# A change to a kernel

A Trainium2 kernel in raw Bass. Each change is traced through the code before it is run; then its result is given, and at the end why.

## The inputs

From the reference program:

~~~python
D_MODEL = 2048
BATCH = 1
SEQ = 256
DEPTH = 2
PLE_DIM = 256
N_BRANCH = 3
BRANCH_W = D_MODEL // 2
W_A = BRANCH_W
S5_GROUP = 16
S5_GROUPS = W_A // S5_GROUP
S5_STATE = 64
S5_DT_MIN = 0.001
S5_DT_MAX = 0.1
W_B = BRANCH_W
HY_ORDER = 2
HY_EMB = 33
HY_FF = 64
HY_DECAY_TARGET = 0.01
HY_FAST_DECAY = 0.3
HY_SLOW_DECAY = 1.5
MLA_HEADS = BRANCH_W // 128
MLA_NOPE = 128
MLA_ROPE = 64
MLA_V = 128
MLA_Q_LORA = D_MODEL // 4
MLA_KV_LORA = D_MODEL // 4
W_C = MLA_HEADS * MLA_V
ROPE_BASE = 10000.0
Q_BLOCK = 128
LN_EPS = 1e-5
RMS_EPS = 1e-6
DEEPNORM_ALPHA = (2 * DEPTH) ** 0.25
DEEPNORM_BETA = (8 * DEPTH) ** -0.25
SPLIT_SIZES = (W_A, W_A, 3 * W_B, W_B, MLA_Q_LORA, MLA_KV_LORA, MLA_ROPE, W_C,
               N_BRANCH * D_MODEL, D_MODEL)
N_IN = sum(SPLIT_SIZES)
kernel_name = "hybrid_s5_hyena_mla_deepnorm_encoder"
~~~

The reference program's inputs, by name, type and shape:

~~~text
x: float32 [1, 256, 2048]
p: float32 [2, 1, 256, 256]
positions: int32 [1, 256]
w_in: float32 [2, 2048, 16448]
s5_lambda_re: float32 [2, 2, 64, 64]
s5_lambda_im: float32 [2, 2, 64, 64]
s5_log_dt: float32 [2, 2, 64]
s5_b_re: float32 [2, 2, 64, 64, 16]
s5_b_im: float32 [2, 2, 64, 64, 16]
s5_c_re: float32 [2, 2, 64, 16, 64]
s5_c_im: float32 [2, 2, 64, 16, 64]
s5_d: float32 [2, 1024]
s5_w_glu: float32 [2, 1024, 1024]
s5_b_glu: float32 [2, 1024]
hy_conv_w: float32 [2, 3, 3072]
hy_conv_b: float32 [2, 3072]
hy_w1: float32 [2, 33, 64]
hy_b1: float32 [2, 64]
hy_w2: float32 [2, 64, 64]
hy_b2: float32 [2, 64]
hy_freq: float32 [2, 2, 64]
hy_w3: float32 [2, 64, 4096]
hy_b3: float32 [2, 4096]
hy_bias: float32 [2, 2, 1024]
mla_q_norm: float32 [2, 512]
mla_w_uq: float32 [2, 512, 1536]
mla_kv_norm: float32 [2, 512]
mla_w_ukv: float32 [2, 512, 2048]
w_lift: float32 [2, 3, 1024, 2048]
w_out: float32 [2, 2048, 2048]
w_ple: float32 [2, 256, 2048]
ln_g: float32 [2, 2048]
ln_b: float32 [2, 2048]
~~~

## The kernel

This version passes the check below. Parts that the changes do not touch are left out, as marked.

~~~python
import math
from contextlib import ExitStack
import numpy as np
import concourse.bass as bass
from concourse import mybir
F32 = mybir.dt.float32
F32R = mybir.dt.float32r
I32 = mybir.dt.int32
ALU = mybir.AluOpType
ACT = mybir.ActivationFunctionType
AX = mybir.AxisListType.X
P = 128
T = 256
# ... lines 14 to 16 left out
W = 1024
WT = W // P
HEADS = 8
LORA_T = 4
# ... lines 21 to 25 left out
CW = 512
STEP = 4
HOPS = T // STEP
SEG = HOPS + 2
RING = 4
BLOCKS = 184
# ... lines 32 to 34 left out
QUARTER = BLK // 4
HALVES = 2 * BLOCKS
# ... lines 37 to 43 left out
PI_3 = TWO_PI - PI_1 - PI_2
PI_LOW = 3.1415925
LN2_1 = 0.693359375
LN2_2 = math.log(2) - LN2_1
# ... lines 48 to 67 stand in the diff
FILLS = {
# ... lines 69 to 75 stand in the diff
    "ple":  [5, 5, 8, 8, 2, 2, 2, 2],
# ... lines 77 to 83 stand in the diff
def nth(layer, stage, bank, n):
    before = sum(FILLS[s][bank] for s in STAGES[:STAGES.index(stage)])
    return layer * PER_LAYER[bank] + (before + 1) + n
def read_out(layer, stage, bank, n):
    return nth(layer, stage, bank, n) + 1
def columns(*parts):
    at, out = 0, {}
    for name, n in parts:
# ... lines 92 to 94 left out
LP, LP_N = columns(("lam_re", COLS), ("lam_im", COLS), ("log_dt", COLS), ("d", WT), ("b_glu", WT),
                   ("conv_w0", 24), ("conv_w1", 24), ("conv_w2", 24), ("conv_b", 24), ("hy_bias", 16),
                   ("q_norm", 4), ("kv_norm", 4),
# ... lines 98 to 101 left out
    def __init__(self, eng, sem, layer, per_layer, first=0):
        self.eng, self.sem, self.base, self.n, self.per = eng, sem, layer * per_layer + first, 0, per_layer
    def did(self, ins):
        ins.then_inc(self.sem, 1)
        self.n += 1
    def wait(self, back=0):
        self.eng.wait_ge(self.sem, self.base + (self.n - back))
# ... lines 109 to 118 left out
def trunk(nc, x, blocks, lp, ln, bc, w1, w2, b3, decay, feats, pT, pos, angles, consts, out):
    with ExitStack() as ctx:
        def sb(name, cols, parts=P, dt=F32):
# ... lines 122 to 127 left out
        WH, WL = sb("WH", BLK, dt=F32R), sb("WL", BLK, dt=F32R)
# ... lines 129 to 141 left out
        def parts(name, at, n):
            return nc.alloc_sbuf_tensor_at(name, [P, n * T], F32R, offset=arena_at + at * T * 4)[:]
        def group(buf, i):
            return buf[:, i * 4 * T:(i + 1) * 4 * T]
        def split(ap, n):
            return ap.rearrange("p (n w) -> p n w", n=n)
        def con(name):
            return CON[:, CP[name][0]:CP[name][1]]
        def par(name, j=0):
            return PAR[:, LP[name][0] + j:LP[name][0] + j + 1]
        slots = [ring[:, s * HALF:(s + 1) * HALF] for s in range(RING)]
        wh = [WH[:, q * QUARTER:(q + 1) * QUARTER] for q in range(4)]
        wl = [WL[:, q * QUARTER:(q + 1) * QUARTER] for q in range(4)]
# ... lines 155 to 159 left out
        PROJ = area(1, 64)
        PROJt = split(PROJ, 64)
# ... lines 162 to 166 left out
        SP = area(85, 5)[:, 0:16 * SEG]
        TH, R4, RR = (area(85, 5)[:, 16 * SEG + i * COLS:16 * SEG + (i + 1) * COLS] for i in range(3))
        E, ET, F, M = area(90, 8), area(98, 4), area(102, 10), area(112, 2)
# ... lines 170 to 178 left out
        YAH, YAL, SIG = parts("YAH", 73, 8), parts("YAL", 81, 8), area(89, 8)
        SQ = area(121, 8)
        RS = area(113, 2)
        PR = area(71, 2)
        ROT = area(65, 4)
# ... lines 184 to 189 stand in the diff
        HH, ED, W3S, B3 = area(81, 8), area(89, 8), area(121, 8), area(41, 2)
        FRE, FIM = area(97, 8), area(105, 8)
        YIM, DEC = area(113, 8), area(113, 4)
# ... lines 193 to 196 left out
        YCH, YCL, YBH, YBL = parts("YCH", 73, 8), parts("YCL", 51, 8), parts("YBH", 105, 8), parts("YBL", 113, 8)
        MIX, PLE = area(25, 16), area(65, 16)
        PLEt = split(PLE, DT)
        GA = split(area(65, 4), 2)
        PTI = area(45, 2)
        MIXH, MIXL = parts("MIXH", 90, 16), parts("MIXL", 106, 16)
# ... lines 203 to 211 left out
        bank = [ctx.enter_context(nc.psum_tensor(f"bank{b}", [P, CW], F32)) for b in range(8)]
        w_loaded = [sem(f"w_loaded{s}") for s in range(RING)]
        w_used = [sem(f"w_used{s}") for s in range(RING)]
        wh_ready = [sem(f"wh_ready{q}") for q in range(4)]
        parts_used = [sem(f"parts_used{q}") for q in range(4)]
# ... lines 217 to 237 left out
        sq_ready, latent_ready, qk_ready = sem("sq_ready"), sem("latent_ready"), sem("qk_ready")
# ... lines 239 to 251 left out
        def load_number(layer, block_, turn=0, per=0):
            if block_ == NEXT:
                return layer * (BLOCKS // 2) + (BLOCKS // 2 + 1)
            return layer * (BLOCKS // 2) + (block_ // 2 + 1) + turn * (per // 2)
# ... lines 256 to 269 stand in the diff
            s = slot(block_, q // 2)
            return slots[s][:, q % 2 * QUARTER:(q % 2 + 1) * QUARTER]
        def make_wh(act, half, layer, *which):
            act.wait_ge(w_loaded[slot(which[0], half)], load_number(layer, *which) * 16)
# ... lines 274 to 279 stand in the diff
                                    ALU.subtract).then_inc(w_used[slot(which[0], q // 2)], 1)
        def make_wl(eng, vec, layer, *which, halves=(0, 1)):
            for half in halves:
                for q in (2 * half, 2 * half + 1):
                    eng.wait_ge(wh_ready[q], split_number(layer, *which))
                    vec.tensor_tensor(wl[q], raw(which[0], q), wh[q].bitcast(F32),
                                      ALU.subtract).then_inc(w_used[slot(which[0], half)], 1)
        @block.sync
        def _(sp):
            flat = blocks.rearrange("l b h p n -> (l b h) p n")
            for s in (0, 1):
                sp.dma_start(slots[s], flat[s]).then_inc(w_loaded[s], 16)
            for i in range(GROUPS):
                sp.dma_start(group(RES, i), group(x, i)).then_inc(x_loaded[i], 16)
            for s in (2, 3):
                sp.dma_start(slots[s], flat[s]).then_inc(w_loaded[s], 16)
            with sp.Fori(1, DEPTH * HALVES // RING) as turn:
                for s in range(RING):
                    sp.wait_ge(w_used[s], turn * 2)
                    sp.dma_start(slots[s], flat[turn * RING + s]).then_inc(w_loaded[s], 16)
            for s in range(2):
                sp.wait_ge(w_used[s], DEPTH * HALVES // RING * 2)
                sp.dma_start(slots[s], flat[s]).then_inc(w_loaded[s], 16)
# ... lines 303 to 308 left out
        def _(pool):
# ... lines 310 to 316 left out
            with pool.Fori(0, DEPTH) as layer:
# ... lines 318 to 321 left out
                for m in range(WT):
# ... lines 323 to 327 left out
                    for t in range(STEP):
                        pool.dma_start(split(U4[32 * t:32 * t + 32, m * T:(m + 1) * T], PAIRS), by_step[t]).then_inc(u4_loaded, 16)
                with pool.Fori(0, WT) as ct:
# ... lines 331 to 335 left out
                    for q in range(PAIRS):
                        for g_ in range(2):
                            rows = slice(32 * q + 16 * g_, 32 * q + 16 * g_ + 16)
                            pool.dma_start(split(U4[rows, bass.ds(ct * T, T)], STEP), by_group[q, g_]).then_inc(y_loaded, 16)
# ... lines 340 to 343 left out
                for c in range(CHUNKS):
# ... lines 345 to 351 left out
                    if c == 0:
                        pool.wait_ge(psum_full[5], nth(layer, "mla", 5, 8))
# ... lines 354 to 362 left out
        def round_phase(dve, st, src, k, r, last=None):
# ... lines 364 to 375 left out
        def _(dve):
# ... lines 377 to 417 left out
            for i in range(GROUPS):
                dve.wait_ge(xh_ready, i + 1)
                v.tensor_tensor(group(XL, i), group(RES, i), group(XH, i).bitcast(F32), ALU.subtract).then_inc(xl_ready, 1)
# ... lines 421 to 425 left out
            with dve.Fori(0, DEPTH) as layer:
# ... lines 427 to 429 left out
                free = lambda ins, b: ins.then_inc(psum_free[b], 1)
# ... lines 431 to 469 left out
                st.did(v.tensor_tensor(S[6], S[6], S[7], ALU.subtract)); st.wait()
# ... lines 471 to 482 left out
                st.did(v.tensor_tensor(lr[2], PA[:, 0:COLS], PB[:, 0:COLS], ALU.subtract)); st.wait()
# ... lines 484 to 487 left out
                def product(a, b, o, n, minus, plus):
# ... lines 489 to 492 left out
                    st.did(v.tensor_tensor(o_r, pa, pb, ALU.subtract)); st.wait()
# ... lines 494 to 526 left out
                with dve.Fori(0, WT) as ct:
# ... lines 528 to 557 left out
                    for g in range(2):
                        v.tensor_tensor(own(E, 0, g), flat(half(T1, 0), g), flat(half(T1, 1), g), ALU.subtract).then_inc(e_ready, 1)
# ... lines 560 to 573 left out
                    v.tensor_tensor(half(CS, 1), half(T2, 1), half(T2, 0), ALU.subtract).then_inc(frac_ready, 1)
# ... lines 575 to 595 left out
                    for g in range(2):
                        v.scalar_tensor_tensor(out=own_f(1, g), in0=flat_f(ft[0], g), scalar=-1.0, in1=flat_f(ft[1], g),
                                               op0=ALU.mult, op1=ALU.subtract).then_inc(f_ready, 1)
# ... lines 599 to 642 left out
                    v.tensor_tensor(state(0), by_seg(half(V, 0)), by_seg(half(T2, 1)), ALU.subtract).then_inc(s_ready, 1)
# ... lines 644 to 655 left out
                for i in range(2):
                    rs = RS[:, i * T:(i + 1) * T]
                    full(4 + i, "mla", 0)
                    free(v.tensor_scalar(rs, bank[4 + i][:, 0:T], 1 / 512, 1e-6, ALU.mult, ALU.add), 4 + i)
                    out_of(4 + i, "mla", 0)
                    dve.wait_ge(root_ready, layer * 4 + (i + 1))
# ... lines 662 to 673 stand in the diff
                cosr, sinr = ROPE[:, 0:T], ROPE[:, T:2 * T]
                def rotate(x1, x2, n, o1, o2, t1, t2):
                    cb, sb_ = (c.unsqueeze(1).to_broadcast([P, n, T]) for c in (cosr, sinr))
                    st.did(v.tensor_tensor(t1, x1, cb, ALU.mult))
                    st.did(v.tensor_tensor(t2, x2, sb_, ALU.mult)); st.wait()
                    st.did(v.tensor_tensor(o1, t1, t2, ALU.subtract)); st.wait()
                    st.did(v.tensor_tensor(t1, x1, sb_, ALU.mult))
                    st.did(v.tensor_tensor(t2, x2, cb, ALU.mult)); st.wait()
                    v.tensor_tensor(o2, t1, t2, ALU.add).then_inc(qk_ready, 1)
                kt = tiles(KT, 0, 4)
                dve.wait_ge(rope_ready, 1)
# ... lines 685 to 699 stand in the diff
                    free(v.tensor_scalar(ARG[0], bank[i][:, 0:T], par(f"b{i + 1}"), par(f"freq{i}"), ALU.add, ALU.mult), i)
                    out_of(i, "mla", 10)
                    round_phase(dve, st, *ARG, arg_ready)
# ... lines 703 to 707 left out
                def short_conv(m):
                    u, o = PROJt[:, m, :], bct[:, m, :]
                    if m:
                        dve.wait_ge(z_in, layer * ZIN + m)
                    st.did(v.tensor_scalar(o, u, par("conv_w1", m), par("conv_b", m), ALU.mult, ALU.add)); st.wait()
                    st.did(v.scalar_tensor_tensor(out=o[:, 1:T], in0=u[:, 0:T - 1], scalar=par("conv_w0", m), in1=o[:, 1:T],
                                                  op0=ALU.mult, op1=ALU.add)); st.wait()
                    v.scalar_tensor_tensor(out=o[:, 0:T - 1], in0=u[:, 1:T], scalar=par("conv_w2", m), in1=o[:, 0:T - 1],
                                           op0=ALU.mult, op1=ALU.add).then_inc(z_in, 1)
                for h in range(HEADS):
                    for i in range(2):
                        n = h * 2 + i
                        pr = PR[:, i * T:(i + 1) * T]
                        full(4 + i, "mla", 1 + h)
                        st.did(v.tensor_reduce(SM[:, i * 4:i * 4 + 1], bank[4 + i][:, 0:T], AX, ALU.max)); st.wait()
                        v.tensor_scalar(SM[:, i * 4 + 1:i * 4 + 2], SM[:, i * 4:i * 4 + 1], -SCALE, None, ALU.mult).then_inc(max_ready, 1)
                    for i in range(2):
                        n = h * 2 + i
                        pr = PR[:, i * T:(i + 1) * T]
                        out_of(4 + i, "mla", 1 + h)
                        st.did(v.reciprocal(SM[:, i * 4 + 3:i * 4 + 4], SM[:, i * 4 + 2:i * 4 + 3])); st.wait()
# ... lines 729 to 739 stand in the diff
                    free(ins, 7)
                    if h < HEADS - 1:
                        make_wl(dve, v, layer, lift_a(3 * h + 3))
                    else:
                        for half in range(2):
                            s_ = slot(B_W3, half)
                            dve.wait_ge(w_loaded[s_], load_number(layer, B_W3) * 16)
                            v.tensor_copy(W3S[:, half * HALF:(half + 1) * HALF], slots[s_]).then_inc(w_used[s_], 2)
                    short_conv(3 * h + 2)
                    if h >= 5:
# ... lines 750 to 753 left out
                        st.did(v.tensor_tensor(gates, gates, PROJ[:, (42 + first) * T:(42 + first + n) * T], ALU.mult))
                    for t in range(2) if h % 2 else ():
                        g = h // 2
                        out_of(t, "lifta", g)
                        full(2 + t, "lifta", g)
# ... lines 759 to 765 stand in the diff
                    dve.wait_ge(dec_loaded, layer * (16 * CHUNKS) + (o * 2 + c + 1) * 16)
                    for q in range(4):
                        full(4 + q, "hyc", n(q))
                        free(v.tensor_tensor(hh[:, q, :], bank[4 + q][:, :], DEC[:, (q % 2) * CW:(q % 2 + 1) * CW], ALU.mult), 4 + q)
                    out_of(6, "hyc", n(2))
                    v.memset(hh[0:1, 2, :], 0.0).then_inc(taps_ready, 1)
                def even_odd(o, c):
# ... lines 773 to 776 left out
                    f, b = HH[:, 0:2 * CW], HH[:, 2 * CW:4 * CW]
                    st.did(v.tensor_tensor(ED[:, 0:2 * CW], f, b, ALU.add))
                    v.tensor_tensor(ED[:, 2 * CW:4 * CW], b, f, ALU.subtract).then_inc(ed_ready, 1)
                def sums(o, c):
                    dve.wait_ge(abs_ready, layer * CHUNKS + (o * 2 + c + 1))
                    st.did(v.tensor_tensor(HH[:, 0:2 * CW], HH[:, 0:2 * CW], HH[:, 2 * CW:4 * CW], ALU.add)); st.wait()
                    v.tensor_tensor(SUM[:, c * CW:(c + 1) * CW], HH[:, 0:CW], HH[:, CW:2 * CW], ALU.add).then_inc(sums_ready, 1)
# ... lines 784 to 842 left out
                def yb_low(half):
                    part = slice(half * 4 * T, (half + 1) * 4 * T)
                    dve.wait_ge(yh_ready, layer * 4 + (3 + half))
                    v.tensor_tensor(YBL[:, part], BC[:, part], YBH[:, part].bitcast(F32), ALU.subtract).then_inc(yl_ready, 1)
# ... lines 847 to 854 left out
                for k in range(24):
# ... lines 856 to 859 left out
                    if s_ == 1 and o == 0:
                        dve.wait_ge(yh_ready, layer * 4 + 2)
                        v.tensor_tensor(YCL, YC, YCH.bitcast(F32), ALU.subtract).then_inc(yl_ready, 1)
# ... lines 863 to 947 left out
                def low_part(i):
                    dve.wait_ge(xh_ready, layer * GROUPS + (GROUPS + i + 1))
                    v.tensor_tensor(group(XL, i), group(RES, i), group(XH, i).bitcast(F32), ALU.subtract).then_inc(xl_ready, 1)
# ... lines 951 to 984 left out
        def _(act):
# ... lines 986 to 992 left out
            for i in range(GROUPS):
                act.wait_ge(x_loaded[i], 16)
                a.activation(group(XH, i), group(RES, i), ACT.Copy).then_inc(xh_ready, 1)
            with act.Fori(0, DEPTH) as layer:
# ... lines 997 to 999 left out
                free = lambda ins, b: ins.then_inc(psum_free[b], 1)
# ... lines 1001 to 1007 left out
                for m in range(WT):
# ... lines 1009 to 1013 left out
                    a.activation(by_step, bank[m % 2][:, T:2 * T].rearrange("p (c t) -> p t c", t=STEP), ACT.Copy).then_inc(moved, 1)
                    if m == 1:
                        act.wait_ge(consts_loaded, 16)
                    if 1 <= m < 5:
                        clear = (E[:, 0:4 * T], E[:, 4 * T:8 * T], F[:, 0:5 * T], F[:, 5 * T:10 * T])[m - 1]
                        a.activation(clear, CON[:, 0:clear.shape[1]], ACT.Copy, scale=0.0).then_inc(zeroed, 1)
                act.wait_ge(tanh_ready, layer * 3 + 3)
                with act.Fori(0, WT) as ct:
                    st.enter(ct, ACT_S5_STEPS)
                    def evict(j):
                        full(j % 2, "s5", ct * 4 + j // 2)
                        a.activation(PROJ[:, bass.ds(ct * (8 * T) + j * T, T)], bank[j % 2][:, T:2 * T], ACT.Copy).then_inc(moved, 1)
# ... lines 1026 to 1043 left out
                    a.activation(UC, U4[:, bass.ds(ct * T, T)], ACT.Copy).then_inc(uc_ready, 1)
# ... lines 1045 to 1057 left out
                    a.activation(rts[:, PAIRS:8, 0:HOPS - 1], rate(PAIRS), ACT.Copy).then_inc(phase_ready, 1)
# ... lines 1059 to 1083 left out
                a.activation(SQ, PROJ[:, 24 * T:32 * T], ACT.Square).then_inc(sq_ready, 1)
# ... lines 1085 to 1089 left out
                for i in range(2):
                    out_of(4 + i, "mla", 0)
                    a.activation(ROOTS[2 * i], RS[:, i * T:(i + 1) * T], ACT.Sqrt).then_inc(root_ready, 1)
                def silu(i):
                    z = PROJ[:, (34 + i * WT) * T:(42 + i * WT) * T]
# ... lines 1095 to 1097 left out
                for m in range(WT):
                    full(m // 2, "glu", 0)
                    ins = a.activation(SIG[:, m * T:(m + 1) * T], bank[m // 2][:, m % 2 * T:(m % 2 + 1) * T], ACT.Sigmoid, bias=par("b_glu", m))
                    if m % 2:
                        free(ins, m // 2)
                for m in range(12):
# ... lines 1104 to 1118 stand in the diff
                    for i in range(2):
# ... lines 1120 to 1126 stand in the diff
                        for half in range(2):
                            make_wh(act, half, layer, lift_a(3 * h + 1 + b))
                        if h % 2 == 0 or b:
                            continue
                        if h == 1:
                            act.wait_ge(qk_ready, layer * 2 + 2)
                        for t in range(2):
                            full(t, "lifta", h // 2)
                            act.wait_ge(psum_free[2 + t], nth(layer, "lifta", 2 + t, h // 2))
                            free(a.activation(GA[:, t, :], bank[t][:, :], ACT.Sigmoid), t)
                    for half in range(2) if h < HEADS - 1 else ():
                        make_wh(act, half, layer, lift_a(3 * h + 3))
                for half in range(2):
                    make_wh(act, half, layer, B_LIFT + 24)
                def yb_high(half):
                    part = slice(half * 4 * T, (half + 1) * 4 * T)
                    act.wait_ge(yb_ready, layer * 2 + (half + 1))
                    a.activation(YBH[:, part], BC[:, part], ACT.Copy).then_inc(yh_ready, 1)
                for k in range(24):
# ... lines 1146 to 1152 stand in the diff
                        c = s_ // 3
                        act.wait_ge(ed_ready, layer * CHUNKS + (o * 2 + c + 1))
                        a.activation(HH, HH, ACT.Abs).then_inc(abs_ready, 1)
                    if s_ in (2, 5):
                        c = s_ // 3
                        for im in range(2):
                            full(4 + im, "hyc", hyc(o, "dft", c, 4 + im))
                            dst = (FIM if im else FRE).rearrange("p (m c) -> p m c", m=2)[:, 1, c * CW:(c + 1) * CW]
                            free(a.activation(dst, bank[4 + im][:, :], ACT.Copy), 4 + im)
                    if s_ == 6:
                        for q in range(4):
                            full(4 + q, "hyc", hyc(o, "turn", 0, 4 + q))
                            free(a.activation(ZT[:, q * CW:(q + 1) * CW], bank[4 + q][:, :], ACT.Copy), 4 + q)
                    make_wh(act, 1, layer, B_LIFT + 24 + k + 1)
# ... lines 1167 to 1175 left out
                    if s_ == 9:
                        full(7, "hyc", hyc(o, "fwd", 1, 7))
                        act.wait_ge(z_in, layer * ZIN + (26 if o else 24))
                        for m in range(8):
                            a.activation(HH[:, m * T:(m + 1) * T], BC[:, m * T:(m + 1) * T], ACT.Copy, scale=par("hy_bias", o * 8 + m)).then_inc(direct_ready, 1)
# ... lines 1181 to 1193 left out
                for m in range(10):
# ... lines 1195 to 1198 left out
                    if m in mix_pairs:
                        for n in mix_pairs[m]:
                            full(4 + n % 4, "ple", n // 4)
                            a.activation(MIXH[:, n * CW:(n + 1) * CW], bank[4 + n % 4][:, :], ACT.Copy).then_inc(mixh_ready, 1)
                    elif m == 7:
                        a.activation(PROJ[:, 58 * T:64 * T], PROJ[:, 58 * T:64 * T], ACT.Sigmoid).then_inc(ples_ready, 1)
# ... lines 1205 to 1218 left out
                for g in range(GROUPS):
# ... lines 1220 to 1227 left out
                    a.activation(group(XH, g), group(RES, g), ACT.Copy).then_inc(xh_ready, 1)
                st.end()
        @block.tensor
        def _(pe):
            mm = nc.tensor.matmul
            for b in range(8):
                pe.sem_inc(psum_free[b], 1)
            for q in range(4):
                pe.sem_inc(parts_used[q], 1)
            with pe.Fori(0, DEPTH) as layer:
                def take_bank(b, stage, n):
                    pe.wait_ge(psum_free[b], nth(layer, stage, b, n))
                def out_of(b, stage, n):
                    pe.wait_ge(psum_free[b], read_out(layer, stage, b, n))
                def done(ins, b):
                    ins.then_inc(psum_full[b], 1)
                pending = []
                def release(ins):
                    if pending:
                        ins.then_inc(*pending.pop(0))
                def settle():
                    while pending:
                        pe.drain().then_inc(*pending.pop(0))
                def unsplit(block_):
                    for half in range(2):
                        pe.wait_ge(w_loaded[slot(block_, half)], load_number(layer, block_) * 16)
                    return ring[:, block_ % 2 * BLK:(block_ % 2 + 1) * BLK]
                def used(block_):
                    for half in range(2):
                        pending.append((w_used[slot(block_, half)], 2))
                def column(w, o, rhs, k, w0=0):
                    for i in range(k):
                        ins = mm(o, w[:, (w0 + i) * P:(w0 + i + 1) * P], rhs(i), start=i == 0, stop=i == k - 1)
                        if i < k - 1:
                            release(ins)
                    return ins
                def half_block(o, half, hi, lo, start, stop, *which):
                    for i in range(8):
                        q = half * 2 + i // 4
                        if i % 4 == 0:
                            pe.wait_ge(w_used[slot(which[0], half)], load_number(layer, *which) * 2 + (i // 4 - 1))
# ... lines 1269 to 1271 left out
                        for n, (w_, x_) in enumerate(((h, hi[:, i, :]), (h, lo[:, i, :]), (l, hi[:, i, :]))):
                            ins = mm(o, w_, x_, start=start and i == 0 and n == 0, stop=stop and i == 7 and n == 2)
                            if i == 3 and n == 2:
                                ins.then_inc(parts_used[q], 1)
# ... lines 1276 to 1283 left out
                token = [slice(t * P, (t + 1) * P) for t in range(2)]
                def part_made(q, *which):
                    pe.wait_ge(w_used[slot(which[0], q // 2)], load_number(layer, *which) * 2 + (q % 2 - 1))
                def token_step(b, x, k, t, q, first, last):
                    hi, lo = (part[:, k, token[t]] for part in x)
# ... lines 1289 to 1293 left out
                def token_block(b, x, j, n, *which):
                    for q in range(4):
# ... lines 1296 to 1302 left out
                        else:
                            release(ins[0])
                            ins[1].then_inc(parts_used[q], 1)
# ... lines 1306 to 1311 left out
                def wide_half(b, half, *which):
                    for i in range(8):
                        q = half * 2 + i // 4
                        if i % 4 == 0:
                            pe.wait_ge(w_used[slot(which[0], half)], load_number(layer, *which) * 2 + (i // 4 - 1))
# ... lines 1317 to 1323 left out
                        if i == 3:
                            ins.then_inc(parts_used[q], 1)
# ... lines 1326 to 1337 left out
                with pe.Fori(0, WT) as ct:
# ... lines 1339 to 1369 left out
                    def lags():
                        pe.wait_ge(f_ready, layer * (2 * WT) + (ct * 2 + 2))
                        take_bank(4, "s5", ct * 3 + 2)
                        for d in range(2):
                            at, first = (1 - d) * 96, (STEP - 1) * (1 - d) * 32
                            for r in range(2):
                                for q in range(PAIRS):
                                    w_ = part_of(E, r, d, q, P)[:, first:first + 32]
# ... lines 1378 to 1383 left out
                    def outputs():
# ... lines 1385 to 1387 left out
                        for q in range(PAIRS):
# ... lines 1389 to 1391 left out
                            for d in range(2):
                                for r in range(2):
                                    f = lambda g: part_of(F, r, d, q, 160)[:, g * 80 + (1 - d) * 16:g * 80 + (1 - d) * 16 + 64]
                                    x_ = part_of(SP, r, d, q, SEG)[:, 2 * d:2 * d + HOPS]
# ... lines 1396 to 1418 left out
                for i in range(2):
# ... lines 1420 to 1425 left out
                    done(ins, 4 + i)
                for k in range(WT):
                    w = unsplit(B_GLU + k // 2)
                    pe.wait_ge(gelu_ready, layer * WT + (k + 1))
                    for m in range(WT):
                        if k == 0 and m % 2 == 0:
                            take_bank(m // 2, "glu", 0)
                        at = (k % 2 * WT + m) * P
                        ins = mm(bank[m // 2][:, m % 2 * T:(m % 2 + 1) * T], w[:, at:at + P], Ut[:, k, :],
                                 start=(k == 0 and m % 2 == 0), stop=(k == WT - 1), skip_group_check=True)
                        if k == WT - 1 and m % 2:
                            done(ins, m // 2)
                        else:
# ... lines 1439 to 1479 stand in the diff
                    for i in range(2):
                        s = bank[4 + i][:, 0:T]
                        tok = slice(i * P, (i + 1) * P)
                        take_bank(4 + i, "mla", 1 + h)
                        release(mm(s, qn[:, h, tok], kn[:, h, :], start=True, stop=False))
                        release(mm(s, qt[r, h // 4, tok], kt[r, 0, :], start=False, stop=False))
# ... lines 1486 to 1492 stand in the diff
                            ins = nc.tensor.transpose(bank[6][:, kt_ * T + i * P:kt_ * T + (i + 1) * P],
                                                      PR[:, i * T + kt_ * P:i * T + (kt_ + 1) * P], ident)
                    done(ins, 6)
# ... lines 1496 to 1503 stand in the diff
                    done(ins, 7)
                    attention(3 * h + 2)
                settle()
                bct = tiles(BC, 0, 24)
                yft = [b.rearrange("p (m c) -> p m c", m=2) for b in (YRE, YIM)]
                def taps(o, c):
                    if o == c == 0:
                        pe.wait_ge(hid_ready, layer * 2 + 2)
                        for half in range(2):
                            pe.wait_ge(w_used[slot(B_W3, half)], load_number(layer, B_W3) * 2)
# ... lines 1514 to 1629 left out
                for g in range(GROUPS):
# ... lines 1631 to 1636 left out
                    for j in range(4) if g < 3 else range(3):
                        which = B_OUT + 4 * g + j if g or j else B_OUT0
                        for q in range(4):
# ... lines 1640 to 1646 left out
                            else:
                                release(first)
                                ins.then_inc(parts_used[q], 1)
# ... lines 1650 to 1653 left out
                for q in range(4):
                    ins = out_step(7, 1, 12 + q, q)
                    if q < 3:
                        ins.then_inc(parts_used[q], 1)
# ... lines 1658 to 1674 left out
def weight_blocks(w_in, w_glu, w_uq, w_ukv, w3, w_lift, w_ple, w_out):
# ... lines 1676 to 1688 left out
    for half in range(2):
        for g in range(2):
            q_cols.append((192 * heads[4 * g:4 * g + 4] + 128 + 32 * half + np.arange(32)).reshape(-1))
    out += [block_of(sum((column_tiles(w_uq, q_cols[m + i]) for i in range(4)), [])) for m in range(0, 12, 4)]
    out += [block_of(sum((column_tiles(w_ukv, 256 * (m + i) + np.arange(P)) for i in range(4)), [])) for m in range(0, 8, 4)]
    for half in range(2):
        v_cols = (256 * heads[4 * half:4 * half + 4] + 128 + np.arange(P)).reshape(-1)
        out.append(block_of(column_tiles(w_ukv, v_cols)))
    lift = []
    rows_by_cols = lambda w, j, at: block_of([w[k * P:(k + 1) * P, at:at + CW] for k in range(4 * j, 4 * j + 4)])
    for n in range(3):
# ... lines 1700 to 1707 stand in the diff
    last = [rows_by_cols(w_out, j, g * CW) for g in range(GROUPS) for j in range(4)]
    out.append(last[0])
    out += [block_of(sum((column_tiles(w_ple, seg(0, m + i)) for i in range(8)), [])) for m in (0, 8)]
    out += last[1:]
    assert len(out) == BLOCKS
# ... lines 1713 to 1732 left out
    half = 32
# ... lines 1734 to 1744 left out
def kernel(x, p, positions, w_in, s5_lambda_re, s5_lambda_im, s5_log_dt, s5_b_re, s5_b_im, s5_c_re, s5_c_im,
# ... lines 1746 to 1753 left out
    arrays = {k: np.asarray(v) for k, v in dict(
# ... lines 1755 to 1757 left out
        q_norm=mla_q_norm, w_uq=mla_w_uq, kv_norm=mla_kv_norm, w_ukv=mla_w_ukv, w_lift=w_lift, w_out=w_out,
# ... lines 1759 to 1772 left out
        ln.append(np.concatenate([feature_tiles(i[k][l]) for k in ("ln_g", "ln_b")], axis=1))
# ... lines 1774 to 1797 left out
~~~

## The check

Each version is built for the chip and then run in the instruction-level simulator with its race detector on. The run must end, and the outputs must be finite and agree with the reference within bounds. A version can fail by a data race, a semaphore race, a deadlock, NaN or inf, wrong values, a read of memory that it has not written, or a refusal by the build. The simulator fills memory that was never written with NaN and refuses most reads of bytes that still belong to an earlier tile.

## Change 1, to the kernel above

~~~diff
--- before.py
+++ after.py
@@ -48,20 +48,20 @@
 HALF_PI = math.pi / 2
 B_AX = 0
 B_S5 = B_AX + 8
-B_LIFT0 = B_S5 + 64
-B_GLU = B_LIFT0 + 1
-B_Q = B_GLU + 4
+B_Q0 = B_S5 + 64
+B_GLU = B_Q0 + 1
+B_Q = B_GLU + 3
 B_K = B_Q + 3
 B_V = B_K + 2
-B_LIFTA = B_V + 1
+B_LIFTA = B_V + 2
 B_W3 = B_LIFTA + 24
 B_LIFT = B_W3 + 1 - 24
 B_PLE = B_LIFT + 72
 B_OUT0 = B_PLE + 10
 B_WPLE = B_OUT0 + 1
 B_OUT = B_WPLE + 1
-assert B_OUT + 16 == BLOCKS and all(b % 2 == 0 for b in (B_S5, B_LIFT0, B_LIFT, B_PLE, B_OUT0, B_OUT))
-UNSPLIT = (11, 12, 14)
+assert B_OUT + 16 == BLOCKS and all(b % 2 == 0 for b in (B_S5, B_Q0, B_LIFT, B_PLE, B_OUT0, B_OUT))
+UNSPLIT = (4, 5, 7)
 SPLITS = BLOCKS - UNSPLIT[2]
 NEXT = BLOCKS
 STAGES = ["ax", "s5", "glu", "mla", "lifta", "hyc", "lift", "ple", "out"]
@@ -69,7 +69,7 @@
     "ax":   [4, 4, 0, 0, 0, 0, 0, 0],
     "s5":   [32, 32, 8, 8, 24, 16, 0, 8],
     "glu":  [1, 1, 1, 1, 0, 0, 0, 0],
-    "mla":  [11, 11, 2, 2, 9, 9, 8, 8],
+    "mla":  [11, 11, 1, 1, 9, 9, 9, 9],
     "lifta": [4, 4, 4, 4, 0, 0, 0, 0],
     "hyc":  [4, 4, 6, 4, 18, 18, 18, 18],
     "lift": [4, 4, 4, 4, 0, 0, 0, 0],
@@ -77,7 +77,7 @@
     "out":  [2, 2, 2, 2, 2, 2, 2, 2],
 }
 ZIN = 24 + 2
-DVE_STEPS, DVE_S5_STEPS = 429, 22
+DVE_STEPS, DVE_S5_STEPS = 439, 22
 SETUP_STEPS = 31
 ACT_STEPS, ACT_S5_STEPS = 8, 1
 PER_LAYER = [sum(FILLS[s][b] for s in STAGES) for b in range(8)]
@@ -184,6 +184,8 @@
         ROOTS = [area(117 + i, 1) for i in range(4)]
         PT = area(89, 4)
         KT, VV = area(93, 4), area(97, 8)
+        CL, CH = parts("CL", 25, 8), parts("CH", 97, 8)
+        ch, cl = CH.rearrange("p (a i k t) -> p i a k t", a=2, i=2, k=2), split(CL, 8)
         QN, QR, QT, KN = area(105, 8), area(113, 4), area(117, 4), area(121, 8)
         YC = area(51, 8)
         BC = area(0, 24)
@@ -256,14 +258,16 @@
         def split_number(layer, block_, turn=0, per=0):
             if block_ == NEXT:
                 return layer * SPLITS + (SPLITS + 1)
-            skipped = 0 if block_ <= B_LIFT0 else UNSPLIT[0] if block_ < B_W3 else UNSPLIT[1] if block_ <= B_OUT0 else UNSPLIT[2]
+            skipped = 0 if block_ <= B_Q0 else UNSPLIT[0] if block_ < B_W3 else UNSPLIT[1] if block_ <= B_OUT0 else UNSPLIT[2]
             return layer * SPLITS + (block_ - skipped + 1) + turn * per
         def hyc(o, step, n, b):
             return o * 9 + {"taps": 2 * n, "dft": 2 * n + 1, "turn": 4, "fwd": 5 + n, "inv": 7 + n}[step]
         def lifted(stage, b, g):
             return g + (g + 1) // 2 if stage == "hyc" and b == 2 else g
         def lift_a(k):
-            return B_LIFTA + k if k else B_LIFT0
+            return B_LIFTA + k
+        def q_block(i):
+            return B_Q + i if i else B_Q0
         def slot(block_, half):
             return block_ % 2 * 2 + half
         def raw(block_, q):
@@ -274,6 +278,14 @@
             for q in (2 * half, 2 * half + 1):
                 act.wait_ge(parts_used[q], split_number(layer, *which))
                 nc.scalar.activation(wh[q], raw(which[0], q), ACT.Copy).then_inc(wh_ready[q], 1)
+        def make_wh_quarter(act, q, layer, *which):
+            act.wait_ge(w_loaded[slot(which[0], q // 2)], load_number(layer, *which) * 16)
+            act.wait_ge(parts_used[q], split_number(layer, *which))
+            nc.scalar.activation(wh[q], raw(which[0], q), ACT.Copy).then_inc(wh_ready[q], 1)
+        def after_q(m):
+            return q_block(m // 4 + 1) if m < 8 else B_K
+        def after_k(m):
+            return B_K + 1 if m < 4 else B_V
         def make_wl_quarter(q, layer, *which):
             nc.vector.wait_ge(wh_ready[q], split_number(layer, *which))
             nc.vector.tensor_tensor(wl[q], raw(which[0], q), wh[q].bitcast(F32),
@@ -662,12 +674,19 @@
                     inv_root(rs, ROOTS[2 * i], ROOTS[2 * i + 1])
                     for j in range(LORA_T):
                         c = PROJt[:, 24 + i * LORA_T + j, :]
-                        v.scalar_tensor_tensor(out=c, in0=c, scalar=par("kv_norm" if i else "q_norm", j), in1=rs,
-                                               op0=ALU.mult, op1=ALU.mult).then_inc(latent_ready, 1)
+                        st.did(v.scalar_tensor_tensor(out=c, in0=c, scalar=par("kv_norm" if i else "q_norm", j), in1=rs,
+                                                      op0=ALU.mult, op1=ALU.mult))
+                    st.wait()
+                    c = PROJ[:, (24 + i * LORA_T) * T:(24 + (i + 1) * LORA_T) * T]
+                    high = CH.rearrange("p (a i n) -> p i a n", a=2, i=2)[:, i]
+                    st.did(v.tensor_copy(high, split(c, 2))); st.wait()
+                    v.tensor_tensor(split(CL[:, i * LORA_T * T:(i + 1) * LORA_T * T], 2), split(c, 2), high.bitcast(F32), ALU.subtract).then_inc(latent_ready, 1)
                 dve.wait_ge(z_ready, layer * 3 + 1)
                 for m in range(WT):
                     out_of(m // 2, "glu", 0)
                     st.did(v.tensor_tensor(SIG[:, m * T:(m + 1) * T], SIG[:, m * T:(m + 1) * T], PROJt[:, 34 + m, :], ALU.mult)); st.wait()
+                for q in range(4):
+                    make_wl_quarter(q, layer, after_q(q))
                 full(3, "glu", 0)
                 for m in range(WT):
                     v.tensor_tensor(Ut[:, m, :], Ut[:, m, :], SIG[:, m * T:(m + 1) * T], ALU.mult).then_inc(glu_done, 1)
@@ -685,15 +704,22 @@
                 dve.wait_ge(glu_done, layer * 8 + 8)
                 rotate(PROJt[:, 32:33, :], PROJt[:, 33:34, :], 1, kt[:, 0:1, :], kt[:, 1:2, :], kt[:, 2:3, :], kt[:, 3:4, :])
                 qr, qt = tiles(QR, 0, 4), tiles(QT, 0, 4)
+                for m in range(4, 12):
+                    make_wl_quarter(m % 4, layer, after_q(m))
                 out_of(0, "mla", 5)
                 out_of(1, "mla", 5)
                 dve.wait_ge(yh_ready, layer * 4 + 1)
                 v.tensor_tensor(YAL, U, YAH.bitcast(F32), ALU.subtract).then_inc(yl_ready, 1)
                 dve.wait_ge(yl_ready, layer * 4 + 1)
                 tq = tiles(ROT, 0, 4)
+                for q in range(4):
+                    make_wl_quarter(q, layer, after_k(q))
                 rotate(qr[:, 0:2, :], qr[:, 2:4, :], 2, qt[:, 0:2, :], qt[:, 2:4, :], tq[:, 0:2, :], tq[:, 2:4, :])
+                for q in range(4):
+                    make_wl_quarter(q, layer, after_k(4 + q))
                 dve.wait_ge(qk_ready, layer * 2 + 2)
                 for i in range(2):
+                    make_wl(dve, v, layer, lift_a(0) if i else B_V + 1)
                     full(i, "mla", 10)
                     if i:
                         dve.wait_ge(hid_ready, layer * 2 + 1)
@@ -729,11 +755,11 @@
                         v.tensor_scalar(pr, pr, SM[:, i * 4 + 3:i * 4 + 4], None, ALU.mult).then_inc(prob_ready, 1)
                     make_wl(dve, v, layer, lift_a(3 * h + 1))
                     short_conv(3 * h)
-                    full(6, "mla", h)
+                    full(6, "mla", 1 + h)
                     free(v.tensor_copy(PT[:, (h % 2) * 2 * T:(h % 2 + 1) * 2 * T], bank[6][:, :]), 6)
                     make_wl(dve, v, layer, lift_a(3 * h + 2))
                     short_conv(3 * h + 1)
-                    full(7, "mla", h)
+                    full(7, "mla", 1 + h)
                     if h == 0:
                         dve.wait_ge(z_ready, layer * 3 + 3)
                     ins = v.tensor_tensor(tiles(YC, 0, 8)[:, h, :], bank[7][:, 0:T], PROJt[:, 50 + h, :], ALU.mult)
@@ -759,7 +785,7 @@
                         free(v.tensor_tensor(mix_part(g, t), GA[:, t, :], bank[2 + t][:, :], ALU.mult), 2 + t)
                 for b in (2, 3):
                     out_of(b, "lifta", 3)
-                out_of(7, "mla", 7)
+                out_of(7, "mla", 8)
                 make_wl(dve, v, layer, B_LIFT + 24)
                 def taps_out(o, c):
                     n = lambda q: hyc(o, "taps", c, 4 + q)
@@ -1104,15 +1130,20 @@
                     full(m % 2, "mla", m // 2)
                     dst = tiles(QN, 0, 8)[:, m, :] if m < 8 else tiles(QR, 0, 4)[:, m - 8, :]
                     free(a.activation(dst, bank[m % 2][:, 0:T], ACT.Copy), m % 2)
+                    make_wh_quarter(act, m % 4, layer, after_q(m))
                 act.wait_ge(glu_done, layer * 8 + 8)
                 a.activation(YAH, U, ACT.Copy).then_inc(yh_ready, 1)
                 for m in range(8):
                     full(m % 2, "mla", 6 + m // 2)
                     free(a.activation(tiles(KN, 0, 8)[:, m, :], bank[m % 2][:, 0:T], ACT.Copy), m % 2)
+                    make_wh_quarter(act, m % 4, layer, after_k(m))
                 for t in range(2):
+                    for half in range(2):
+                        make_wh(act, half, layer, lift_a(0) if t else B_V + 1)
                     for tok in range(2):
-                        full(2 + tok, "mla", t)
-                        free(a.activation(VV[:, tok * W + t * CW:tok * W + (t + 1) * CW], bank[2 + tok][:, :], ACT.Copy), 2 + tok)
+                        b = (2, 6)[t] + tok
+                        full(b, "mla", 0)
+                        free(a.activation(VV[:, tok * W + t * CW:tok * W + (t + 1) * CW], bank[b][:, :], ACT.Copy), b)
                     act.wait_ge(arg_ready, layer * 2 + (t + 1))
                     a.activation(H2 if t else H1, ARG[2], ACT.Sin).then_inc(hid_ready, 1)
                 for h in range(HEADS):
@@ -1120,7 +1151,7 @@
                         n = h * 2 + i
                         act.wait_ge(max_ready, layer * 16 + (n + 1))
                         if h:
-                            full(6, "mla", h - 1)
+                            full(6, "mla", h)
                         free(a.activation(PR[:, i * T:(i + 1) * T], bank[4 + i][:, 0:T], ACT.Exp, bias=SM[:, i * 4 + 1:i * 4 + 2],
                                           scale=SCALE, accum_out=SM[:, i * 4 + 2:i * 4 + 3]), 4 + i)
                     for b in range(2):
@@ -1146,7 +1177,7 @@
                     o, s_ = k // 12, k % 12
                     make_wh(act, 0, layer, B_LIFT + 24 + k + 1)
                     if k == 0:
-                        out_of(7, "mla", 7)
+                        out_of(7, "mla", 8)
                         full(3, "lifta", 3)
                         a.activation(YCH, YC, ACT.Copy).then_inc(yh_ready, 1)
                     if s_ in (1, 4):
@@ -1439,41 +1470,54 @@
                             release(ins)
                     if k % 2:
                         used(B_GLU + k // 2)
-                cq, ckv = (lambda i: PROJt[:, 24 + i, :]), (lambda i: PROJt[:, 28 + i, :])
-                pe.wait_ge(latent_ready, layer * 8 + 8)
+                def three(o, b, q, i, m):
+                    for k in range(LORA_T):
+                        hi, lo = ch[:, i, k // 2, k % 2, :], cl[:, i * LORA_T + k, :]
+                        h, l = (w_[q][:, k * P:(k + 1) * P] for w_ in (wh, wl))
+                        for n, (w_, x_) in enumerate(((h, hi), (h, lo), (l, hi))):
+                            ins = mm(o, w_, x_, start=(k == n == 0), stop=(k == LORA_T - 1 and n == 2))
+                            if k < LORA_T - 1 or n < 2:
+                                release(ins)
+                    done(ins, b)
+                    pending.append((parts_used[q], 1))
+                pe.wait_ge(latent_ready, layer * 2 + 1)
                 for m in range(12):
-                    w = unsplit(B_Q + m // 4)
                     take_bank(m % 2, "mla", m // 2)
-                    done(column(w, bank[m % 2][:, 0:T], cq, LORA_T, w0=4 * (m % 4)), m % 2)
-                    if m % 4 == 3:
-                        used(B_Q + m // 4)
+                    part_made(m % 4, q_block(m // 4))
+                    three(bank[m % 2][:, 0:T], m % 2, m % 4, 0, m)
+                pe.wait_ge(latent_ready, layer * 2 + 2)
                 for m in range(8):
-                    w = unsplit(B_K + m // 4)
                     take_bank(m % 2, "mla", 6 + m // 2)
-                    done(column(w, bank[m % 2][:, 0:T], ckv, LORA_T, w0=4 * (m % 4)), m % 2)
-                    if m % 4 == 3:
-                        used(B_K + m // 4)
+                    part_made(m % 4, B_K + m // 4)
+                    three(bank[m % 2][:, 0:T], m % 2, m % 4, 1, m)
                 pe.wait_ge(late_loaded, layer * 64 + 48)
                 take_bank(0, "mla", 10)
                 done(mm(bank[0][:, 0:T], W1[0:33, :], FE[0:33, :], start=True, stop=True), 0)
                 for half in range(2):
-                    w = unsplit(B_V + half).rearrange("p (k c) -> p k c", k=4)
+                    b = (2, 6)[half]
                     for t in range(2):
-                        take_bank(2 + t, "mla", half)
-                        for i in range(LORA_T):
-                            ins = mm(bank[2 + t][:, :], ckv(i)[:, t * P:(t + 1) * P], w[:, i, :], start=(i == 0), stop=(i == LORA_T - 1))
-                            if i < LORA_T - 1:
+                        take_bank(b + t, "mla", 0)
+                    for k in range(LORA_T):
+                        part_made(k, B_V + half)
+                        for t in range(2):
+                            hi, lo = ch[:, 1, k // 2, k % 2, token[t]], cl[:, LORA_T + k, token[t]]
+                            for n, (x_, w_) in enumerate(((hi, wh), (lo, wh), (hi, wl))):
+                                ins = mm(bank[b + t][:, :], x_, w_[k], start=(k == n == 0), stop=(k == LORA_T - 1 and n == 2))
+                                if n < 2:
+                                    release(ins)
+                            if k == LORA_T - 1:
+                                done(ins, b + t)
+                            elif t:
+                                ins.then_inc(parts_used[k], 1)
+                            else:
                                 release(ins)
-                        done(ins, 2 + t)
-                    used(B_V + half)
+                    pending.append((parts_used[LORA_T - 1], 1))
                 pe.wait_ge(hid_ready, layer * 2 + 1)
                 take_bank(1, "mla", 10)
                 done(mm(bank[1][:, 0:T], W2[0:64, :], H1[0:64, :], start=True, stop=True), 1)
                 pe.wait_ge(qk_ready, layer * 2 + 2)
                 for b in (0, 1):
                     out_of(b, "mla", 9)
-                out_of(2, "mla", 1)
-                out_of(3, "mla", 1)
                 qn, qt, kn, kt = tiles(QN, 0, 8), tiles(QT, 0, 4), tiles(KN, 0, 8), tiles(KT, 0, 4)
                 for h in range(HEADS):
                     r = slice(32 * (h % 4), 32 * (h % 4) + 32)
@@ -1486,7 +1530,7 @@
                         done(mm(s, qt[r, 2 + h // 4, tok], kt[r, 1, :], start=False, stop=True), 4 + i)
                     attention = lambda k: gated_block("lifta", k // 6, k % 6, (xh, xl), (split(YAH, WT), split(YAL, WT)), lift_a(k))
                     attention(3 * h)
-                    take_bank(6, "mla", h)
+                    take_bank(6, "mla", 1 + h)
                     for i in range(2):
                         pe.wait_ge(prob_ready, layer * 16 + (h * 2 + i + 1))
                         for kt_ in range(2):
@@ -1496,8 +1540,11 @@
                     if h == 1:
                         pe.wait_ge(yl_ready, layer * 4 + 1)
                     attention(3 * h + 1)
-                    out_of(6, "mla", h)
-                    take_bank(7, "mla", h)
+                    if h == 0:
+                        for b in (2, 3, 7):
+                            out_of(b, "mla", 0)
+                    out_of(6, "mla", 1 + h)
+                    take_bank(7, "mla", 1 + h)
                     for k in range(2):
                         ins = mm(bank[7][:, 0:T], VV[:, k * W + h * P:k * W + (h + 1) * P],
                                  PT[:, (h % 2) * 2 * T + k * T:(h % 2) * 2 * T + (k + 1) * T], start=(k == 0), stop=(k == 1))
@@ -1700,8 +1747,8 @@
         for g in range(GROUPS):
             lift += [rows_by_cols(w_in, j, gates + n * D + g * CW) for j in range(4)]
             lift += [rows_by_cols(w_lift[n], j, g * CW) for j in range(2)]
-    out.insert(B_LIFT0, lift[0])
-    out += lift[1:24]
+    out.insert(B_Q0, out.pop(B_Q))
+    out += lift[:24]
     out.append(np.concatenate([w3[:, :2 * W], w3[:, 2 * W:]], axis=0))
     out += lift[48:] + lift[24:48]
     out += [block_of(column_tiles(w_in, seg(ple, m))) for m in range(6, DT)]
~~~

### Trace

1. Hunks in order.
 - Block map: B_Q0=72, B_GLU=73, B_Q=76, B_K=79, B_V=81, B_LIFTA=83; UNSPLIT becomes (4, 5, 7).
 - FILLS "mla" is 1 for banks 2,3 and 9 for banks 6,7. DVE_STEPS is 439.
 - New F32R views CL (area 25..32) and CH (area 97..104, on VV).
 - `split_number`, `lift_a`, `q_block`, `make_wh_quarter`, `after_q`, `after_k`.
 - DVE: latents rounded into CH/CL, `latent_ready` 2 per layer, added wl quarters, bank 6/7 numbers shifted.
 - ACT: added wh quarters, VV from banks 2,3 then 6,7.
 - PE: `three`, the V loop, moved `out_of` waits. Host: block order.

2. Does the block map agree with the host list? Initially 72..75 are GLU, 76..78 Q, 79..80 K, 81..82 V. `out.insert(B_Q0, out.pop(B_Q))` puts the first Q at 72, GLU at 73..76, Q at 77,78. `q_block(1)`=77, `q_block(2)`=78. Then `lift[:24]` fills 83..106, w3 is 107, B_LIFT+24=108, B_OUT+16=184. The map agrees.

3. Are the split numbers consecutive? 72 gives 73; 77-4+1=74; 78 gives 75; K 76,77; V 78,79; 83 gives 80; 106 gives 103; 108-5+1=104; 166 gives 162; 169-7+1=163; 183 gives 177=SPLITS. No gap.

4. Steps: each i adds four `scalar_tensor_tensor` and one copy to `st`, 10 in all; 429+10=439.

5. CL over its own source. PROJ starts at area 1, so PROJt tile 24 is area 25, exactly CL tile 0. The subtraction reads c and writes the same elements, after `st.did(v.tensor_copy(high, split(c, 2))); st.wait()`. Both sides are [P, 2, 512]. Latent tile j sits in CH at tile 4*(j//2)+2*i+j%2; PE reads `ch[:, i, k // 2, k % 2, :]`, the same tile. CL is read linearly as written. MIX, also at area 25, comes only in lifta, long after. The subtraction carries the increment and follows the waited copy, so PE sees both parts.

6. Could VV writes destroy CH while PE still reads it? i=1 lies in tiles 2,3,6,7. ACT at t=0 writes VV columns 0..511 and 1024..1535: tiles 0,1,4,5, which hold i=0, last read by the Q matmuls, before `full(2, "mla", 0)`. At t=1, tok=0 writes tiles 2,3 once bank 6 is done; the only matmuls still outstanding are k=3, t=1, reading tile 7. tok=1 writes tiles 6,7 after bank 7 is done. The Trainium skill's TensorE page states that matmuls complete in program order, so tiles 2,3 are finished with at bank 6's signal.

7. Earlier tenants of 97..104: ET and F from S5. DVE writes CH after `full(4 + i, "mla", 0)`, whose matmuls follow S5's on PE and the ACT square. Buffers in left-out lines cannot be judged.

8. PE now starts Q on `latent_ready` layer*2+1, with i=1 unfinished on DVE. ACT writes QR tile 1 (area 114), which is RS of i=1, at m=9. Is DVE finished? PE m=4 needs `part_made(0, 77)`, whose wl DVE makes after both i trips. m=9 is later, so the write is ordered. ACT's m=0..3 writes go to QN, areas 105..108, while i=1 names 114, 119, 120, 29..32 and CH.

9. Quarter handshake, first trips. PE m=0 uses quarter 0 of block 72 and leaves `parts_used[0]` pending; m=1's first release posts it. ACT m=0 frees bank 0, then waits `parts_used[0]>=74`. m=2 needs only that freed bank. ACT m=3 waits `parts_used[3]`, posted by m=4's first matmul; m=4 needs wl q0 of 77, which DVE makes before it waits on q3. No cycle. Block 77 loads once 75 is used; the last GLU release entries, block 76's, are popped in m=0's eleven releases.

10. Middle: DVE's `for m in range(4,12)` makes 78 then 79. 79 q3 waits ACT m=11, which needs `parts_used[3]` from the first K matmul, which needs 79 q0, made before. `glu_done` for ACT is produced before that loop. K m=4 needs 80 q0, made after the YAL subtraction, for which ACT's YAH already ran. Closed alike.

11. Last trips. 81 q3 waits on K m=7's pending release. The hid matmul has no `release`, but V's first matmul pops it, needing, besides the waits before the hid matmul, only 81 q0 and banks 2,3. `make_wh(B_V+1)` q3 (number 79) needs half 1's first matmul, which needs 82 q0 and banks 6,7 fill 0; DVE makes q0 first. After half 1, `parts_used[3]` is pending again: PE waits hid_ready 1 (ACT t=0, before block 83's wh), the qk and fill 9 conditions, then the first score matmul releases it. Bank 4,5 were freed by RS. ACT t=1 then completes wh of 83, and DVE wl.

12. wh and wl overwrite: wh waits `parts_used`, wl waits `wh_ready`, so both follow the last PE reader. In V, `parts_used[k]` for k < 3 is on the t=1 last product, after the t=0 reads of the same quarter; for k=3 it is queued in `pending` after both.

13. Fill numbers. Banks 0,1: Q 0..5, K 6..9, one at 10: 11. Banks 2,3: one. Banks 6,7: V fill 0, heads 1..8: 9. DVE `full(6/7, 1 + h)`, ACT `full(6, "mla", h)` meaning head h-1, `out_of(7, "mla", 8)`: all match. Could VV be read before it is written? At h=0 PE waits `out_of` for 2, 3, 7 fill 0, and `out_of(6, 1)` covers bank 6. lifta's take of banks 2,3 counts from the new FILLS sum.

14. `w_used` mixes PE +2 and DVE +1 per slot. For 77, DVE increments only after `wh_ready`, after `w_loaded`, after SP saw 75's full count; `part_made` for q0 wants 2L-1, first met by DVE. For 72 the counts are already past the threshold.

15. Operands: quarters are 512 columns, four 128-wide tiles for Q/K and one 512-wide k chunk for V; output is at most one bank. CH and CL are written by DVE as F32R, and PE pairs F32R with F32R.

16. Weighing: no fault follows from printed lines. The riskiest access is ACT's VV write over CH with half 1's last matmul outstanding; the tile interleave plus `full(b, "mla", 0)` closes it. Residual doubt lies in left-out buffer placements. The forecast is a pass.

Verdict before the run: it passes the check (chance of passing: 84 in 100).

### Result

The version passed the check. It also gave the right result on a Trainium2 chip.

## Why change 1 passed

A near version deadlocked:

~~~text
DeadlockException: Deadlock detected!
simulate(): machine quiescent with 7 timeline(s) still parked — deadlock:
  Core 0: PE waits for ACT, ACT waits for PE.
  The program has branches, so an instruction said to be still to come may never run.
  Core 0: PE is stuck at I-8449 (RegisterAlu, just before kernel.py:1530): psum_free6 (Sem134) is 1 and must be >= 2. ACT I-5278 (Activation, kernel.py:1146) would add 1, but comes 2 instructions after I-5272, where ACT is stuck; 30 more instructions would add to it.
[cut]
~~~

From that version to this one:

~~~diff
--- before.py
+++ after.py
@@ -1519,6 +1519,4 @@
                 for b in (0, 1):
                     out_of(b, "mla", 9)
-                for b in (2, 3, 6, 7):
-                    out_of(b, "mla", 0)
                 qn, qt, kn, kt = tiles(QN, 0, 8), tiles(QT, 0, 4), tiles(KN, 0, 8), tiles(KT, 0, 4)
                 for h in range(HEADS):
@@ -1543,4 +1541,7 @@
                         pe.wait_ge(yl_ready, layer * 4 + 1)
                     attention(3 * h + 1)
+                    if h == 0:
+                        for b in (2, 3, 7):
+                            out_of(b, "mla", 0)
                     out_of(6, "mla", 1 + h)
                     take_bank(7, "mla", 1 + h)
~~~

The change leaves the last quarter's release of the second V block unposted: `pending.append((parts_used[LORA_T - 1], 1))`. The W2 matmul calls only `done`, so the first later matmul to post it is the first score product, `release(mm(s, qn[:, h, tok], kn[:, h, :], start=True, stop=False))`. ACT needs it before it can empty banks 6 and 7. For `t` = 1 it first runs `make_wh(act, half, layer, lift_a(0) if t else B_V + 1)`, whose quarter 3 waits for `parts_used[3]` >= 80.

The near version put `out_of(b, "mla", 0)` for banks 2, 3, 6, 7 ahead of that score product. The message shows the cycle: PE wants `psum_free6` >= 2, which is `read_out` for layer 0, fill 0 (0 + 1 + 0 + 1), and it holds 1. The ACT activation that would add to it comes 2 instructions after I-5272, where ACT is stuck, likely the quarter 3 wait.

This version waits for banks 2, 3 and 7 only after `attention(3 * h + 1)`, with bank 6 covered by `out_of(6, "mla", 1 + h)`. VV is still ordered before its first read in the bank 7 matmuls. The deciding rule comes from the code: an increment held in `pending` must be attached to an instruction before any wait that depends on it.

The trace in hindsight. The forecast was right. Step 11 decided it: it found `parts_used[3]` pending after the second V half, listed the waits before the head loop, and named the first score matmul as its release. Step 13 closed the other side, that the moved waits still precede the reads of VV. Step 16 ranked the VV write over CH as riskiest; the near run shows that the handshake of step 11 was as close to failing. Step 7 is incomplete: `E = area(90, 8)` ends at area 97, so E also held the first tile of CH; its S5 matmuls precede the write in the same way, so the conclusion stands. Steps 7 and 14 (for block 72) rested on left-out lines, and step 15 took the quarter width from a left-out constant. The run settles those doubts for the simulator, and the correct result on the chip agrees.

To carry over. When releases are queued to ride on a later matmul, check at each moved or added wait on that engine whether the queue is empty. If it is not, check whether the engine being waited for needs the queued increment first.
